# A change to a kernel

A Trainium2 kernel in raw Bass. Each change is traced through the code before it is run; then its result is given, and at the end why.

## The inputs

From the reference program:

~~~python
D_MODEL = 1024
BATCH = 1
SEQ = 512
DEPTH = 2
CHUNK = 64
LEFT_CHUNKS = 8
BAND_CHUNKS = LEFT_CHUNKS + 1
BAND_LEN = BAND_CHUNKS * CHUNK
HEAD_DIM = 64
MIX_A_WIDTH = D_MODEL // 2
MIX_B_WIDTH = D_MODEL - MIX_A_WIDTH
A_HEADS = MIX_A_WIDTH // HEAD_DIM
MAX_REL = 2 * CHUNK
SSM_GROUP = 16
SSM_GROUPS = MIX_B_WIDTH // SSM_GROUP
SSM_STATE = 64
DT_MIN = 1e-3
DT_MAX = 1e-1
C_WIDTH = D_MODEL
C_HEADS = C_WIDTH // HEAD_DIM
SB_BLOCK = 128
D_FF = -(-8 * D_MODEL // (3 * 256)) * 256
DEEPNORM_ALPHA = (2 * DEPTH) ** 0.25
DEEPNORM_BETA = (8 * DEPTH) ** -0.25
LN_EPS = 1e-5
N_EVEN = (DEPTH + 1) // 2
N_ODD = DEPTH // 2
EVEN_IN = 3 * MIX_A_WIDTH + MIX_B_WIDTH
ODD_IN = 3 * C_WIDTH
kernel_name = "hybrid_chunkattn_s5_stickbreak_deepnorm"
~~~

The reference program's inputs, by name, type and shape:

~~~text
x: float32 [1, 512, 1024]
even_w_in: float32 [1, 1024, 2048]
even_rel_bias: float32 [1, 8, 257]
ssm_lambda_re: float32 [1, 32, 64]
ssm_lambda_im: float32 [1, 32, 64]
ssm_b_re: float32 [1, 32, 64, 16]
ssm_b_im: float32 [1, 32, 64, 16]
ssm_c_re: float32 [1, 32, 16, 64]
ssm_c_im: float32 [1, 32, 16, 64]
ssm_d: float32 [1, 32, 16]
ssm_log_dt: float32 [1, 32]
ssm_glu_w: float32 [1, 512, 512]
ssm_glu_b: float32 [1, 512]
even_w_out: float32 [1, 1024, 1024]
odd_w_in: float32 [1, 1024, 3072]
odd_w_out: float32 [1, 1024, 1024]
ffn_w1: float32 [2, 1024, 2816]
ffn_w3: float32 [2, 1024, 2816]
ffn_w2: float32 [2, 2816, 1024]
ln_mix_g: float32 [2, 1024]
ln_mix_b: float32 [2, 1024]
ln_ffn_g: float32 [2, 1024]
ln_ffn_b: float32 [2, 1024]
~~~

## The kernel

This version passes the check below. Parts that the changes do not touch are left out, as marked.

~~~python
import math
from contextlib import ExitStack
import numpy as np
import concourse.bass as bass
from concourse import mybir
P = 128
D = 1024
S = 512
KT = D // P
NT = S // P
DFF = 2816
FT = DFF // P
WA = 512
AT = WA // P
# ... lines 15 to 20 left out
G, GI, PS = 32, 16, 64
PAIRS = G // 2
GQ = G // AT
PQ = PAIRS // AT
L = P // GI
NC = S // L
# ... lines 27 to 30 left out
WB = 1024
RAW = 3
WS = 5
# ... lines 34 to 39 left out
JOINED = 6
# ... lines 41 to 63 left out
def build(nc, x, even_w_in, rel, lam_re, lam_im, b_re, b_im, c_re, c_im, d_skip, log_dt, glu_w, glu_b,
          even_w_out, odd_w_in, odd_w_out, w1, w3, w2, ln_mix_g, ln_mix_b, ln_ffn_g, ln_ffn_b, out):
    loads, load_of, users = [], [], []
# ... lines 67 to 72 left out
    def tiles_of(w, r0, c0, cols, n):
        return w[r0:r0 + n * P, c0:c0 + cols].rearrange("(k p) n -> p k n", p=P)
    def row_tiles(w, r0, c0, cols):
        block_of(tiles_of(w, r0, c0, cols, WB // cols))
    ewi, ewo = even_w_in[0], even_w_out[0]
    owi, owo = odd_w_in[0], odd_w_out[0]
# ... lines 79 to 97 left out
    P1, P4, P2, P5, P6, P7, P3 = range(7)
    HALF0, HALF1, FULL = "half 0", "half 1", "full"
    BATCHES = JOINED // 2
    G_ORDER = [16, 17] + list(range(2 * JOINED, FREE_TILES)) + list(range(18, FT))
    G_PLAIN = len(G_ORDER)
# ... lines 103 to 110 left out
    UNITS = [[unit_of(name) for name in order.split()] + [(FULL, (j,)) for j in range(G_PLAIN - tail, G_PLAIN)]
             for order, tail in zip(OUT_ORDER, TAILS)]
    JOINT = [[unit for unit in row if unit[0] not in (HALF0, HALF1, FULL)] for row in UNITS]
    GS = 7 * BATCHES
    SUMS = ("3t", "1t", "2t", "4t"), ("1s", "3s", "N", "L")
    def ffn_blocks(layer):
# ... lines 117 to 125 left out
        for kind, part in UNITS[layer]:
# ... lines 127 to 136 left out
            elif kind in (P2, P4):
                if part not in lower_left:
                    lower_left[part] = len(loads)
                    loads.append(tiles_of(w2[layer], (JOINED + 2 * part) * P, 0, S, 2))
                    users.append([])
                users[lower_left[part]].append(len(load_of))
                load_of.append(lower_left[part])
            else:
# ... lines 145 to 152 stand in the diff
        feature_tile(owi, D + m * P)
    OOUT = len(load_of)
    for k in range(KT):
        row_tiles(owo, k * P, 0, D)
    ffn_blocks(1)
    NBLK = len(load_of)
    def passed(b):
        return sum(b >= f + 2 * FT for f in FFN)
    def paired(b):
        return any(f + PLAIN_BLOCKS <= b < f + 2 * FT for f in FFN)
    def ordinary(n):
        return n - 2 * SEVENS * passed(n)
    def slot(b):
        return (b + (PRODUCT_SLOTS - 2 * SEVENS) * passed(b)) % WS
    def raw_slot(b):
# ... lines 168 to 173 stand in the diff
        return out_first(layer) + len(UNITS[layer])
    def out_block(layer, kind, b):
        return out_first(layer) + UNITS[layer].index((kind, b))
    def joint_upto(layer, kind, b):
        return layer * GS + JOINT[layer].index((kind, b)) + 1
# ... lines 179 to 220 left out
    with ctx:
# ... lines 222 to 224 left out
        def put(name, shape, dt=F32, off=None):
            o = at[0] if off is None else off
            t = nc.alloc_sbuf_tensor_at(name, shape, dt, offset=o)
            size = (4 * int(np.prod(shape[1:])) + 31) // 32 * 32
            if off is None:
                at[0] += size
            return t, o + size
        def fixed(name, shape, dt=F32):
            return put(name, shape, dt)[0]
        raw = fixed("raw", [P, RAW, WB])
        whi = fixed("whi", [P, WS, WB], F32R)
        wlo = fixed("wlo", [P, WS, WB], F32R)
        x_region = at[0]
        xhi = fixed("xhi", [P, KT, S], F32R)
        xlo = fixed("xlo", [P, KT, S], F32R)
        arena = at[0]
        t1, o = put("t1", [P, JOINED, S], F32, x_region)
        t2a, _ = put("t2a", [P, 2, S], F32, o)
        t3, o = put("t3", [P, JOINED, S], F32, x_region + 4 * S * KT)
        t2b, _ = put("t2b", [P, 2, S], F32, o)
        h = fixed("h", [P, NT, D])
        g_region = at[0]
# ... lines 247 to 249 left out
        g_full, _ = put("g_full", [P, FT, S], F32, g_region + 4 * FT * S)
# ... lines 251 to 254 left out
        t_full, _ = put("t_full", [P, 4, KT // 2, 2 * P], F32, o)
# ... lines 256 to 263 left out
        sg = fixed("sg", [P, 2, S])
# ... lines 265 to 316 left out
        y8, _ = put("y8", [P, L, GQ // 2 * GI], F32, e[0])
        uP = even("uP", [P, L, NC])
        kept, _ = put("kept", [P, S], F32, e[0])
# ... lines 320 to 338 left out
        assert o <= win_at + 4 * 4 * PQ * P
        ohi, o = put("ohi", [P, KT // 2, S], F32R, g_region)
        olo, o = put("olo", [P, KT // 2, S], F32R, o)
        oqk_hi, o = put("oqk_hi", [P, 2, 2, S], F32R, o)
        oqk_lo, o = put("oqk_lo", [P, 2, 2, S], F32R, o)
        ov, o = put("ov", [P, NT, D], F32, o)
        keep, o = put("keep", [P, 2, 2 * S], F32, o)
# ... lines 346 to 351 stand in the diff
        gk_dram = nc.dram_tensor("gk_scratch", (AT, P, P), F32, kind="Internal").ap()
        rel_dram = nc.dram_tensor("rel_scratch", (A_HEADS, 5 * P), F32, kind="Internal").ap()
        def sem(name):
            return ctx.enter_context(nc.semaphore(name))
        w_landed = [sem(f"w_landed{i}") for i in range(RAW)]
        w_hi, w_lo, w_used = sem("w_hi"), sem("w_lo"), sem("w_used")
        first_hi, first_lo = sem("first_hi"), sem("first_lo")
        x_landed = [sem(f"x_landed{i}") for i in range(NT)]
        lam_landed, b_landed, c_landed, rel_landed, glub_landed, d_landed = (
            sem(n) for n in ("lam_landed", "b_landed", "c_landed", "rel_landed", "glub_landed", "d_landed"))
        const_ready, const_zero = sem("const_ready"), sem("const_zero")
        turned, x_hi, x_ready = sem("turned"), sem("x_hi"), sem("x_ready")
        proj_out, v_out = sem("proj_out"), sem("v_out")
        dt_ready, m_ready, mag_ready, arg_ready, trig_ready, count_ready, ramp_ready, angle_done, angle_ready = (
            sem(n) for n in ("dt_ready", "m_ready", "mag_ready", "arg_ready", "trig_ready", "count_ready", "ramp_ready",
                             "angle_done", "angle_ready"))
        pl_ready, pl_turned, c_turned, par_out = (
            sem(n) for n in ("pl_ready", "pl_turned", "c_turned", "par_out"))
        u_stored, gk_stored, bd_ready = sem("u_stored"), sem("gk_stored"), sem("bd_ready")
        u_landed = [sem(f"u_landed{i}") for i in range(AT)]
        toep_landed = sem("toep_landed")
        wn_ready, cx_ready, gk_ready, xs_ready, decay_ready = (
            sem(n) for n in ("wn_ready", "cx_ready", "gk_ready", "xs_ready", "decay_ready"))
        ssm_done = sem("ssm_done")
        ssm_out = [sem(f"ssm_out{i}") for i in range(2)]
        tables_ready, pool_self = sem("tables_ready"), sem("pool_self")
        phases_ready = sem("phases_ready")
        relext_ready, rel_stored = sem("relext_ready"), sem("rel_stored")
        bias_landed = [sem(f"bias_landed{i}") for i in range(2)]
        s_done, s_biased, s_exp, p_ready, pt_done, pt_out, pv_done, ao_hi, ao_out = (
            sem(n) for n in ("s_done", "s_biased", "s_exp", "p_ready", "pt_done", "pt_out",
                             "pv_done", "ao_hi", "ao_out"))
        ao_kept = sem("ao_kept")
        y_gelu, y_hi, y_ready, glu_done, glu_sig, ob_ready, ob_hi, mix_b = (
            sem(n) for n in ("y_gelu", "y_hi", "y_ready", "glu_done", "glu_sig", "ob_ready", "ob_hi", "mix_b"))
        acc_half = sem("acc_half")
        acc_done, var_ready, std_ready, h_ready, h_last, lnp_landed, h_landed = (
            sem(n) for n in ("acc_done", "var_ready", "std_ready", "h_ready", "h_last", "lnp_landed", "h_landed"))
        silu_ready, g_ready, g_hi, g_lo = (sem(n) for n in ("silu_ready", "g_ready", "g_hi", "g_lo"))
        joint_hi, joint_lo, g_sum, t_sum, part_read = (
            sem(n) for n in ("joint_hi", "joint_lo", "g_sum", "t_sum", "part_read"))
        t_landed = [sem(f"t_landed{b}") for b in range(BATCHES)]
        x_sum, t_hi, t_lo = sem("x_sum"), sem("t_hi"), sem("t_lo")
# ... lines 395 to 401 stand in the diff
        omix_hi, omix = sem("omix_hi"), sem("omix")
        early_done, early_added = sem("early_done"), sem("early_added")
        dve_self, act_self = sem("dve_self"), sem("act_self")
        out_stored = sem("out_stored")
# ... lines 406 to 433 left out
        def run_ends(runs):
            return [m for m, _, end in runs if end == KT]
        EARLY_K = KT // 2
        MIX_AT = {6: 0, 9: 1, 12: 2, 15: 3, 20: 4, 21: 5, 23: 6}
        EARLY_AT = {20: (0, 1), 21: (2, 3), 22: (4, 5), 23: (6,), 24: (7,)}
        EARLY_BANK = (6, 7, 6, 7, 6, 6, 6, 7)
        def bank_added(i):
            return max([j + 1 for j in range(i) if EARLY_BANK[j] == EARLY_BANK[i]], default=0)
# ... lines 442 to 448 stand in the diff
            return [run for run in runs if run[0] < 2 * KT]
        def oqk_ends(n):
            return [m for m, _, end in oqk_runs(n) if end == KT]
        MAG_, AR_, AI_, F_, E_, _, TH8_, TURN8_ = range(8)
        def scratch(k):
            return ps[0:PAIRS, 6 + k // 4, k % 4 * P:(k % 4 + 1) * P]
        angles, turns = psf[:, 4 * S:4 * S + PAIRS * NC], psf[:, 0:PAIRS * NC]
# ... lines 456 to 467 left out
        def raw_of(b):
            if b < AT:
                return raw[:, raw_slot(b), :].rearrange("p (k g i) -> p k i g", k=KT, i=GI)
            return raw[:, raw_slot(b), :]
        def by_channel(w):
            return w.rearrange("p (k i g) -> p k i g", k=KT, i=GI)
# ... lines 474 to 485 left out
        def kept_of(i, part, parts=1):
# ... lines 487 to 500 left out
        def g_part(kind, b):
            if kind == P5:
                return gt[:, b % 2, :].rearrange("p (k n) -> p k n", k=2)
            k0 = 2 * b + (JOINED if kind in (P2, P4) else 0)
            return g_full[:, k0:k0 + 2, 2 * P * (kind in (P7, P4)):2 * P * (kind in (P7, P4)) + 2 * P]
        def joint_part(t, layer, kind, b):
            e = 2 * JOINT[layer].index((kind, b)) % (2 * JOINED)
# ... lines 508 to 513 stand in the diff
            eng = nc.sync
            issued = [0]
            def weights_upto(n):
                while issued[0] < len(loads) and users[issued[0]][0] < n:
                    r = issued[0]
                    b = users[r][0]
                    last = users[r - RAW][-1] if r >= RAW else -1
                    if last >= 0 and not paired(last):
                        sp_.wait_ge(w_lo, ordinary(last + 1))
                        for layer in range(2):
                            if out_first(layer) <= last < out_end(layer):
                                kind, part = UNITS[layer][last - out_first(layer)]
                                if kind == P1:
                                    sp_.wait_ge(t_sum, max(t_sum_upto(layer, f"{n}t{part}") for n in (1, 2)))
                                if kind in (P2, P4):
                                    sp_.wait_ge(t_sum, t_sum_upto(layer, f"4t{part}"))
                    if last >= 0 and paired(last):
                        layer = passed(last)
# ... lines 532 to 537 stand in the diff
                    issued[0] += 1
                    for layer in range(2):
                        if out_first(layer) <= b < out_end(layer):
# ... lines 541 to 546 stand in the diff
                    eng.dma_start(store[:, 2 * b:2 * b + 2, :], tiles_of(w2[layer], k0 * P, S, S, 2)).then_inc(t_landed[b], 16)
            xt = x[0].rearrange("(t p) d -> t p d", p=P)
            eng.dma_start(pl[:, 7, :], lam_re[0].rearrange("(a b) p -> a (b p)", b=2)).then_inc(lam_landed, 16)
            eng.dma_start(pl[:, 8, :], lam_im[0].rearrange("(a b) p -> a (b p)", b=2)).then_inc(lam_landed, 16)
# ... lines 551 to 573 left out
            def store_u(q):
                sp_.wait_ge(proj_out, q + 1)
# ... lines 576 to 661 left out
        def _(pool):
# ... lines 663 to 678 left out
            def first_lower(half):
                if half:
                    pool.wait_ge(w_hi, 1)
# ... lines 682 to 684 left out
                eng.tensor_tensor(by_channel(wlo[:, 0, :])[:, cols], raw_of(0)[:, cols],
                                  by_channel(whi[:, 0, :].bitcast(F32))[:, cols], ALU.subtract).then_inc(
                                      w_lo if half else first_lo, 1)
            def lower_upto(n):
                while split[0] < min(n, NBLK):
                    b = split[0]
                    pool.wait_ge(w_hi, ordinary(b + 1))
# ... lines 692 to 698 stand in the diff
                own[0] += 1
                ins.then_inc(pool_self, 1)
                pool.wait_ge(pool_self, own[0])
            def sum_of_products(o_, a, b, c, d, op, signal, value):
                n = int(np.prod(o_.shape[1:]))
                t0, t1 = (gt[:, k, 0:n].rearrange("p (a b c) -> p a b c", b=o_.shape[2], c=GI) for k in range(2))
# ... lines 705 to 707 left out
                eng.tensor_tensor(o_, t0, t1, op).then_inc(signal, 1)
# ... lines 709 to 718 left out
            def build_out(q, half):
# ... lines 720 to 722 left out
                lo = half * (L // 2)
# ... lines 724 to 756 left out
            def norm(n, f):
                lower_upto(f + 2)
            def plain_lowers(layer):
# ... lines 760 to 767 left out
                split[0] = out_end(layer)
            norm(0, FFN[0])
            plain_lowers(0)
            pool.wait_ge(g_ready, FT)
            pool.wait_ge(joint_lo, max(joint_upto(0, P5, b) for b in range(BATCHES)))
            pool.wait_ge(g_sum, max(g_sum_upto(0, f"N{b}") for b in range(BATCHES)))
            eng.memset(newest, 1.0).then_inc(const_zero, 1)
# ... lines 775 to 782 stand in the diff
                    lower_upto(min(OQK + m + WS + 1, OOUT + WS))
            lower_upto(OOUT + WS)
            norm(2, FFN[1])
            plain_lowers(1)
            norm(3, NBLK)
        @block.scalar
        def _(act):
# ... lines 790 to 792 left out
            def slot_free(b):
                if b >= WS and paired(b - WS):
                    layer = passed(b) - 1
                    act.wait_ge(half_used, layer * PRODUCTS + min(
                        PRODUCTS, 2 * (PRODUCT_SLOTS + b - FFN[layer] - 2 * FT + 1) - HALVES))
                elif b >= WS:
                    act.wait_ge(w_used, ordinary(b - WS + 1))
# ... lines 800 to 809 stand in the diff
                ins.then_inc(act_self, 1)
                act.wait_ge(act_self, own[0])
            def first_upper(half):
                if half == 0:
                    act.wait_ge(w_landed[0], 16)
                cols = slice(half * KT // 2, (half + 1) * KT // 2)
                eng.copy(by_channel(whi[:, 0, :])[:, cols], raw_of(0)[:, cols]).then_inc(w_hi if half else first_hi, 1)
            def upper_x(n, t):
                act.wait_ge(turned, NT * n + t + 1)
                c = turned_at(n, t)
                eng.copy(xhi[:, :, t * P:(t + 1) * P],
                         psf[:, c:c + D].rearrange("p (k n) -> p k n", k=KT)).then_inc(x_hi, 1)
# ... lines 822 to 837 left out
            def project_out(n, dst, scale=None):
                act.wait_ge(w_used, ordinary((n if n < AT else n + 4) + 1))
# ... lines 840 to 891 left out
            def qk_out(n):
# ... lines 893 to 977 left out
            def glu_gate(m):
                if m % 2:
                    act.wait_ge(w_used, ordinary(GLU + m // 2 + 1))
# ... lines 981 to 997 left out
            glu_upper(2)
            glu_upper(3)
            def norm(n, f):
# ... lines 1001 to 1017 stand in the diff
                def t_upper(j):
                    act.wait_ge(x_sum, 4 * layer + (0, 2, 1, 3)[j] + 1)
                    eng.copy(thi[:, j], t_full[:, j]).then_inc(t_hi, 1)
                def plain_gate(m):
                    c = layer * FT + m
                    act.wait_ge(w_used, ordinary(f + (2 * m if m < PLAIN else m + PLAIN) + 1))
                    if m >= 2:
                        act.wait_ge(g_ready, c - 1)
                    eng.activation(sg[:, m % 2, :], ps[:, 2 * (m % 2), :], ACT.Silu).then_inc(silu_ready, 1)
                def half_upper(s):
# ... lines 1028 to 1030 left out
                    if s < HALVES:
                        act.wait_ge(w_used, ordinary(last_plain + 1 - WS + s // 2 + 1))
                    else:
                        act.wait_ge(half_used, layer * PRODUCTS + s - HALVES + 1)
                    if p in SUM_ORDER:
                        act.wait_ge(w_sum, sums_upto(layer, i, {P5: P6, P6: P3}.get(p, p)))
                        src = ps[:, SUM_BANK[p], :] if p in SUM_BANK else own_sum(p)
                    else:
                        b_ = pair_block(layer, i, p == P4)
                        act.wait_ge(*landed(b_))
                        src = raw_part(b_, p != P1)
                    eng.copy(whi_half[:, half_slot(layer, s), :], src).then_inc(half_hi, 1)
                def keep_p1(i):
                    g = layer * SEVENS + i
                    act.wait_ge(half_used, products_upto(layer, i, P1))
# ... lines 1046 to 1059 left out
                def joint_upper(kind, b):
# ... lines 1061 to 1069 left out
                    hi = joint_part(gsh, layer, kind, b)
# ... lines 1071 to 1074 left out
                def out_upper(u):
                    kind, part = UNITS[layer][u]
                    b_ = out_first(layer) + u
# ... lines 1078 to 1132 left out
                rounded[0] = out_end(layer)
            for k in range(KT):
                upper_upto(EOUT + k)
            upper_upto(FFN[0])
            norm(0, FFN[0])
# ... lines 1138 to 1152 stand in the diff
                if n >= 2:
                    act.wait_ge(k_ready, segments_upto(n - 1))
                eng.activation(piece_cols(keep[:, n % 2], w), z_of(n), ACT.Sigmoid, scale=-1.0).then_inc(keep_ready, 1)
                act.wait_ge(keep_ready, n + 1)
# ... lines 1157 to 1164 left out
            def oqk_outs(n):
                act.wait_ge(w_used, ordinary(OQK + n + 1))
                if n >= 4 and n % 2 == 0:
                    act.wait_ge(z_done, 3 * (n // 2 - 1))
                hi = oqk_hi[:, n // 2 % 2, n % 2, :]
                if n % 2 == 0:
                    eng.mul(hi, ps[:, qk_bank(n), :], QSCALE).then_inc(qk_hi, 1)
                else:
                    eng.copy(hi, ps[:, qk_bank(n), :]).then_inc(qk_hi, 1)
            def pair_out(j):
# ... lines 1175 to 1177 left out
                eng.copy(sg[:, j % 2, :], ps[:, 7, :]).then_inc(o_out, 1)
            def mix_upper(j):
                act.wait_ge(o_out, j + 1)
                if j >= EARLY_K:
                    act.wait_ge(w_used, ordinary(OOUT))
# ... lines 1183 to 1208 left out
        def _(dve):
# ... lines 1210 to 1219 left out
            def tt(o_, a, b, op):
                return eng.tensor_tensor(o_, a, b, op)
# ... lines 1222 to 1228 left out
            def products4(a_r, a_i, b_r, b_i, n, shape, held=t4):
                v4 = [t[:, 0:n] if len(shape) == 1 else
# ... lines 1231 to 1236 left out
            def cmul(o_r, o_i, a_r, a_i, b_r, b_i, n, shape):
                v4 = products4(a_r, a_i, b_r, b_i, n, shape, table4)
# ... lines 1239 to 1373 left out
            def rotate(q, part):
# ... lines 1375 to 1398 left out
                if part == 2:
                    settle()
                    v4 = products4(zr[:], zi[:], fr_, fi_, PQ * NC, (PQ, NC))
# ... lines 1402 to 1490 left out
            def norm(n):
                dve.wait_ge(lnp_landed, 32 * (n + 1))
                def both(t):
                    return psf[:, 2 * t * S:2 * (t + 1) * S]
                def statistics(t):
                    def residual(o_, rows):
                        link(eng.scalar_tensor_tensor(out=o_, in0=rows, scalar=ALPHA if n == 0 else 1.0, in1=o_,
                                                      op0=ALU.mult, op1=ALU.add))
                    if t < NT - 1:
                        dve.wait_ge(acc_done, (NT - 1) * n + t + 1)
                        residual(both(t), h[:, t, :])
                    for c in range(2):
                        if t == NT - 1:
                            if c == 0:
                                dve.wait_ge(acc_half, n + 1)
                            else:
                                dve.wait_ge(w_used, ordinary((EOUT + KT, out_end(0), OOUT + KT, out_end(1))[n]))
                            residual(ps[:, 2 * t + c, :], h[:, t, c * S:(c + 1) * S])
                        count(eng.bn_stats(stats[:, t, c, :], ps[:, 2 * t + c, :]))
                    settle()
                    link(eng.bn_aggr(mv[:, t, :], stats[:, t].rearrange("p a b -> p (a b)")))
                    eng.tensor_scalar(lns[:, t, 0:1], mv[:, t, 1:2], EPS, None, ALU.add).then_inc(var_ready, 1)
                def centre(t):
                    link(eng.scalar_tensor_tensor(out=both(t), in0=both(t), scalar=mv[:, t, 0:1],
                                                  in1=lnp[:, 0, :], op0=ALU.subtract, op1=ALU.mult))
                    dve.wait_ge(std_ready, NT * n + t + 1)
                    link(eng.reciprocal(lns[:, t, 2:3], lns[:, t, 1:2]))
                    for c in range(2 if n == 3 and t == NT - 1 else 1):
                        cols = slice(c * S, (c + 1) * S) if n == 3 and t == NT - 1 else slice(0, D)
                        eng.scalar_tensor_tensor(out=h[:, t, cols], in0=both(t)[:, cols], scalar=lns[:, t, 2:3],
                                                 in1=lnp[:, 1, cols], op0=ALU.mult, op1=ALU.add).then_inc(
                                                     h_ready if t < NT - 1 else h_last, 1)
                for t in range(NT):
                    statistics(t)
                    if n < 3 and t == 2:
                        lower_x(n + 1, 1)
                    centre(t)
                    if n < 3 and t == 1:
                        lower_x(n + 1, 0)
                if n < 3:
                    lower_x(n + 1, 2)
                    lower_x(n + 1, 3)
            def ffn(layer):
# ... lines 1534 to 1624 left out
                def joint_lower(kind, b):
                    dve.wait_ge(joint_hi, joint_upto(layer, kind, b))
                    lo, hi = (joint_part(t, layer, kind, b) for t in (gsl, gsh))
# ... lines 1628 to 1639 left out
                def out_lower(u):
                    b_ = out_first(layer) + u
# ... lines 1642 to 1664 left out
                def t_sums(name, b):
                    upper = raw[:, raw_slot(out_block(layer, P1, b)), :].rearrange("p (k n) -> p k n", k=2)
# ... lines 1667 to 1677 left out
                    if name == "4t":
                        b_ = out_block(layer, P4, b)
# ... lines 1680 to 1732 left out
                dve.wait_ge(w_lo, ordinary(out_first(layer) + FIRST_UNITS))
                for u in range(FIRST_UNITS, len(UNITS[layer])):
# ... lines 1735 to 1737 left out
                    out_lower(u)
                    sums(SUMS_BEHIND[layer].get(u, ""))
            dve.wait_ge(h_landed, 16 * NT)
# ... lines 1741 to 1746 stand in the diff
                dve.wait_ge(keep_ready, n + 1)
                if n >= 2:
                    dve.wait_ge(wt_done, n - 1)
# ... lines 1750 to 1768 left out
            def qk_lower(n):
                dve.wait_ge(qk_hi, n + 1)
                hi = oqk_hi[:, n // 2 % 2, n % 2, :].bitcast(F32)
                lo = oqk_lo[:, n // 2 % 2, n % 2, :]
                eng.scalar_tensor_tensor(out=lo, in0=ps[:, qk_bank(n), :], scalar=QSCALE if n % 2 == 0 else 1.0, in1=hi,
                                         op0=ALU.mult, op1=ALU.subtract).then_inc(qk_out, 1)
            for n in range(LEAD):
                qk_lower(n)
            def mix_lower(j):
                dve.wait_ge(omix_hi, j + 1)
                hi, lo = (ohi, olo) if j < EARLY_K else (xhi, xlo)
                tt(lo[:, j, :], sg[:, j % 2, :], hi[:, j, :].bitcast(F32), ALU.subtract).then_inc(omix, 1)
            def early_add(i):
                t, half = EARLY[i]
                c = slice(half * S, (half + 1) * S)
                if i < len(EARLY) - 1:
                    dve.wait_ge(early_done, i + 1)
                else:
                    dve.wait_ge(w_used, ordinary(OOUT + EARLY_K))
# ... lines 1788 to 1794 stand in the diff
                if 0 <= n < PIECES:
                    stick_weights(n)
                for m in oqk_ends(n):
# ... lines 1798 to 1813 left out
        def _(pe):
# ... lines 1815 to 1819 left out
            def feature_major(b, o_, hi, lo, nk=KT, col=0, cols=P, ready=None):
                pe.wait_ge(w_lo, ordinary(b + 1))
# ... lines 1822 to 1829 left out
            def token_rows(b, k, r, width, hi, lo, t, bank, n_half, start, stop, half0=0):
                open_ = any(out_first(layer) <= b < out_end(layer) for layer in range(2))
                c = slice(t * P, (t + 1) * P)
                for half in range(half0, half0 + n_half):
                    w = slice(r * width + half * S, r * width + half * S + S)
                    o_ = ps[:, bank + half, :]
                    eng.matmul(o_, hi[:, k, c], whi[:, slot(b), w], start=start, stop=False, skip_group_check=open_)
                    eng.matmul(o_, hi[:, k, c], wlo[:, slot(b), w], start=False, stop=False, skip_group_check=open_)
                    mm = eng.matmul(o_, lo[:, k, c], whi[:, slot(b), w], start=False, stop=stop, skip_group_check=open_)
                return mm
            def three_wide(o_, x_hi_, x_lo_, w_hi_, w_lo_, start, stop):
                eng.matmul(o_, x_hi_, w_hi_, start=start, stop=False, skip_group_check=True)
                eng.matmul(o_, x_hi_, w_lo_, start=False, stop=False, skip_group_check=True)
                return eng.matmul(o_, x_lo_, w_hi_, start=False, stop=stop, skip_group_check=True)
# ... lines 1844 to 1938 left out
            def ssm_products(steps):
                for q, s in steps:
# ... lines 1941 to 1952 left out
                    if s == 2:
# ... lines 1954 to 1956 left out
                        for g in range(GQ):
                            a, b = g // 2, g % 2
                            rows = slice(b * PS, (b + 1) * PS)
                            for part, w in enumerate((winr, wini)):
                                o_ = bank[rows, part * PQ * NC + a * NC:part * PQ * NC + (a + 1) * NC]
# ... lines 1962 to 2125 left out
            def overlapped(n, parts):
                pe.wait_ge(x_ready, NT * n + 2)
                for i, part in enumerate(parts):
                    part(0)
                    if i in (1, 2):
                        turn_normed(n, i + 1)
                pe.wait_ge(x_ready, NT * (n + 1))
                for part in parts:
                    part(1)
            def ffn(layer):
# ... lines 2136 to 2154 left out
                def seventh(i, p):
# ... lines 2156 to 2168 left out
                    if p in (P2, P5):
                        row = p == P5
# ... lines 2171 to 2181 left out
                    o_ = (p1p6 if p in (P1, P6) else p2p3 if p in (P2, P3) else p5p7)(i)[:, half * 2 * P:(half + 1) * 2 * P]
# ... lines 2183 to 2203 left out
                def joint(u):
# ... lines 2205 to 2210 left out
                    hi, lo = (joint_part(t, layer, kind, part) for t in (gsh, gsl))
# ... lines 2212 to 2219 left out
                def plain_half(u):
# ... lines 2221 to 2224 left out
                    if half:
                        pe.wait_ge(part_read, max(read_upto(layer, p) for p in (P5, P7)))
                    for ts in ((2, 3), (0, 1)):
                        if u == 0 and ts == (0, 1):
                            pe.wait_ge(g_ready, (layer + 1) * FT)
# ... lines 2230 to 2236 left out
                    mm.then_inc(w_used, 1)
                def plain_full(u):
                    pe.wait_ge(w_lo, ordinary(first + u + 1))
                    ready(u)
                    pe.wait_ge(part_read, max(read_upto(layer, p) for p in (P5, P7)))
                    for t in range(NT):
                        mm = token_rows(first + u, G_ORDER[units[u][1][0]], 0, D, ghi, glo, t, 2 * t, 2, False, False)
                    mm.then_inc(w_used, 1)
                for u in range(len(units) - TAILS[layer]):
                    kind = units[u][0]
                    if kind in (HALF0, HALF1):
                        plain_half(u)
                    elif kind == FULL:
                        plain_full(u)
                    else:
                        joint(u)
# ... lines 2253 to 2275 stand in the diff
                    if n > 1:
# ... lines 2277 to 2284 stand in the diff
                for k in range(k0, k1):
                    mm = three(ps[:, qk_bank(n), :], wh[:, k], wl[:, k], xhi[:, k, :], xlo[:, k, :], k == 0,
                               k == KT - 1)
                if k1 == KT:
                    mm.then_inc(w_used, 1)
            def stick_scores(n):
                p = n // 3
                if n % 3 == 0:
                    pe.wait_ge(qk_out, 2 * p + 2)
# ... lines 2294 to 2327 left out
            def early_part(i):
                t, half = EARLY[i]
                if i == 0:
                    pe.wait_ge(omix, EARLY_K)
                    pe.wait_ge(qk_out, 2 * KT)
# ... lines 2333 to 2336 left out
                for k in range(EARLY_K):
                    b = OOUT + k
                    if i == 0:
                        pe.wait_ge(w_lo, ordinary(b + 1))
                    c, w = slice(t * P, (t + 1) * P), slice(half * S, (half + 1) * S)
                    eng.matmul(ps[:, EARLY_BANK[i], :], ohi[:, k, c], whi[:, slot(b), w], start=k == 0, stop=False)
                    eng.matmul(ps[:, EARLY_BANK[i], :], ohi[:, k, c], wlo[:, slot(b), w], start=False, stop=False)
                    mm = eng.matmul(ps[:, EARLY_BANK[i], :], olo[:, k, c], whi[:, slot(b), w], start=False,
                                    stop=k == EARLY_K - 1)
                    if i == len(EARLY) - 1 and k < EARLY_K - 1:
                        mm.then_inc(w_used, 1)
# ... lines 2348 to 2354 stand in the diff
                    m, _, end = runs.pop(0)
                    oqk(m, 0, SCORES_BEHIND)
                    runs = [(m, SCORES_BEHIND, end)]
# ... lines 2358 to 2374 left out
            def mix_wanted(k):
                pe.wait_ge(omix, k + 1)
                pe.wait_ge(w_lo, ordinary(OOUT + k + 1))
# ... lines 2378 to 2403 left out
def kernel(**inputs):
# ... lines 2405 to 2408 left out
    for name in _INS:
        a = np.ascontiguousarray(inputs[name])
        arrays[f"in_{name}"] = a
        args.append(nc.dram_tensor(f"in_{name}", a.shape, mybir.dt.from_np(a.dtype), kind="ExternalInput").ap())
# ... lines 2413 to 2416 left out
~~~

## The check

Each version is built for the chip and then run in the instruction-level simulator with its race detector on. The run must end, and the outputs must be finite and agree with the reference within bounds. A version can fail by a data race, a semaphore race, a deadlock, NaN or inf, wrong values, a read of memory that it has not written, or a refusal by the build. The simulator fills memory that was never written with NaN and refuses most reads of bytes that still belong to an earlier tile.

## Change 1, to the kernel above

~~~diff
--- before.py
+++ after.py
@@ -145,8 +145,15 @@
                 load_of.append(None)
     ffn_blocks(0)
     OV = len(load_of)
-    for k in range(KT):
-        row_tiles(owi, k * P, 2 * D, D)
+    V_UNITS = [(p, part) for p in (P1, P2, P4, P7, P6, P5, P3) for part in range(2)]
+    V_END = OV + len(V_UNITS)
+    V_SUMS = [(P7, 0), (P7, 1), (P5, 0), (P6, 0), (P5, 1), (P6, 1), (P4, 0), (P4, 1)]
+    for p, part in V_UNITS:
+        if p in (P1, P2, P3):
+            k0 = 2 * part + (0 if p == P1 else KT // 2)
+            row_tiles(owi, k0 * P, 2 * D + S * (p == P3), S)
+        else:
+            load_of.append(None)
     OQK = len(load_of)
     for m in range(KT):
         feature_tile(owi, m * P)
@@ -168,6 +175,14 @@
         return load_of[b] % RAW
     def landed(b):
         return w_landed[load_of[b] % RAW], 16 * (load_of[b] // RAW + 1)
+    def v_block(p, part):
+        return OV + V_UNITS.index((p, part))
+    def v_used(p, part=1):
+        return ordinary(v_block(p, part) + 1)
+    def summed(b):
+        return OV <= b < V_END and load_of[b] is None
+    def v_sum_upto(p, part):
+        return V_SUMS.index((p, part)) + 1
     def out_first(layer):
         return FFN[layer] + 2 * FT
     def out_end(layer):
@@ -346,6 +361,16 @@
         wq, o = put("wq", [P, 2, 2 * S], F32, o)
         wT, o = put("wT", [P, 2, NT, S], F32, o)
         assert o <= g_region + 2 * 4 * FT * S, o - g_region
+        s_hi, o = put("s_hi", [P, 3, KT // 2, 2 * P], F32R, g_region)
+        s_lo, o = put("s_lo", [P, 3, KT // 2, 2 * P], F32R, o)
+        xf, o = put("xf", [P, KT, 2 * P], F32, o)
+        assert o <= g_region + 4 * S * 16
+        v1, o = put("v1", [P, 2, 2, S], F32, g_region + 4 * S * 24)
+        v2, o = put("v2", [P, 2, 2, S], F32, o)
+        v3, o = put("v3", [P, 2, 2, S], F32, o)
+        v4, o = put("v4", [P, 2, 2, S], F32, o)
+        s_full, o = put("s_full", [P, 2, KT // 2, 2 * P], F32, o)
+        assert o <= g_region + 2 * 4 * FT * S
         ps = ctx.enter_context(nc.psum_tensor("ps", [P, 8, S], F32))
         psf = ps[:].rearrange("p b n -> p (b n)")
         u_dram = nc.dram_tensor("u_scratch", (AT, P, S), F32, kind="Internal").ap()
@@ -395,7 +420,10 @@
         w_sum, half_hi, plain_lo, sum_lo, half_used = (
             sem(n) for n in ("w_sum", "half_hi", "plain_lo", "sum_lo", "half_used"))
         p1_kept, base_ready, middle, row_full = (sem(n) for n in ("p1_kept", "base_ready", "middle", "row_full"))
-        ov_done, ov_out, qk_hi, qk_out = (sem(n) for n in ("ov_done", "ov_out", "qk_hi", "qk_out"))
+        ov_out, qk_hi, qk_out = (sem(n) for n in ("ov_out", "qk_hi", "qk_out"))
+        right_landed = [sem(f"right_landed{part}") for part in range(2)]
+        v_sum, xf_ready, s_sum, s_rounded, s_lowered, v_first, v_kept, v_added = (
+            sem(n) for n in ("v_sum", "xf_ready", "s_sum", "s_rounded", "s_lowered", "v_first", "v_kept", "v_added"))
         z_done, beta_ready, keep_ready, k_ready, w_ready, wt_done, wt_act, wt_dve, opv_done, o_out, newest_ready = (
             sem(n) for n in ("z_done", "beta_ready", "keep_ready", "k_ready", "w_ready", "wt_done", "wt_act",
                              "wt_dve", "opv_done", "o_out", "newest_ready"))
@@ -442,7 +470,11 @@
         EARLY = [(t, half) for t in range(NT) for half in range(2)]
         LEAD = 2
         SCORES_BEHIND = 3
-        OV_ORDER = (3, 0, 1, 2)
+        S_ORDER = (P7, P6, P5, P3)
+        V_BANK = {P1: 0, P2: 0, P4: 2, P7: 0, P6: 0, P5: 4, P3: 4}
+        V_FIRST = (P1, P7, P6, P5)
+        V_ADDS = ([(P4, 0), (P4, 1), (P7, 0), (P7, 1)] + [(P6, t) for t in range(2) for _ in range(3)]
+                  + [(P5, 0), (P5, 1), (P3, 0), (P3, 1)])
         def oqk_runs(n):
             p, r = divmod(n + 1, 3)
             runs = (((2 * p + 2, 0, 5),), ((2 * p + 2, 5, 8), (2 * p + 3, 0, 3)), ((2 * p + 3, 3, 8),))[r]
@@ -508,6 +540,16 @@
             return t[:, e:e + 2, :]
         def out_banks(kind):
             return {P1: (5, 7), P6: (5, 7), P7: (5, 7), P5: (1, 3), P3: (1, 3), P4: (4, 6), P2: (0, 2)}[kind]
+        def s_part(t, p):
+            return t[:, S_ORDER.index(p) % 3]
+        def v_store(p, part):
+            return {P5: v1, P6: v2, P7: v3, P4: v4}[p][:, part]
+        def source_of(b):
+            if summed(b):
+                return v_store(*V_UNITS[b - OV]).rearrange("p k n -> p (k n)")
+            return raw_of(b)
+        def v_added_upto(p, t):
+            return max(i + 1 for i, add in enumerate(V_ADDS) if add == (p, t))
         block = ctx.enter_context(nc.Block())
         @block.sync
         def _(sp_):
@@ -532,6 +574,9 @@
                         i, row = divmod(last - FFN[layer] - PLAIN_BLOCKS, 2)
                         sp_.wait_ge(w_sum, sums_upto(layer, i, SUM_ORDER[-1]))
                         sp_.wait_ge(plain_lo, plain_lowers_upto(layer, i, P4 if row else P2))
+                    if OV <= last < V_END and V_UNITS[last - OV][0] != P3:
+                        p, part = V_UNITS[last - OV]
+                        sp_.wait_ge(v_sum, v_sum_upto(P5 if p == P1 else P4, part))
                     src = loads[r]
                     dst = raw[:, r % RAW, :].rearrange("p (k n) -> p k n", k=src.shape[1])
                     eng.dma_start(dst, src).then_inc(w_landed[r % RAW], 16)
@@ -541,6 +586,14 @@
                             kind, part = UNITS[layer][b - out_first(layer)]
                             if kind == P1:
                                 load_right(layer, part)
+                    if b == out_end(0) - 1:
+                        load_right_columns()
+            def load_right_columns():
+                sp_.wait_ge(joint_lo, GS)
+                for part in range(2):
+                    for k0, p in ((0, P5), (KT // 2, P6)):
+                        eng.dma_start(v_store(p, part), tiles_of(owi, (k0 + 2 * part) * P, 2 * D + S, S, 2)).then_inc(
+                            right_landed[part], 16)
             def load_right(layer, b):
                 sp_.wait_ge(half_used, products_upto(layer, SEVENS - 1, P1 if b < 2 else P3))
                 for k0, store in ((JOINED + 2 * b, t3), (2 * b, t1)):
@@ -692,7 +745,7 @@
                     hi, lo = whi[:, slot(b), :].bitcast(F32), wlo[:, slot(b), :]
                     if b < AT:
                         hi, lo = by_channel(hi), by_channel(lo)
-                    eng.tensor_tensor(lo, raw_of(b), hi, ALU.subtract).then_inc(w_lo, 1)
+                    eng.tensor_tensor(lo, source_of(b), hi, ALU.subtract).then_inc(w_lo, 1)
                     split[0] += 1
             own = [0]
             def link(ins):
@@ -775,8 +828,33 @@
             pool.wait_ge(const_zero, 3)
             eng.affine_select(out=newest, in_=newest, compare_op=ALU.is_equal, fill=0.0, base=S - P - 1,
                               pattern=[[-1, S]], channel_multiplier=1).then_inc(newest_ready, 1)
+            def v_sums(p, part):
+                upper, lower = (raw[:, raw_slot(v_block(q, part)), :].rearrange("p (k n) -> p k n", k=2) for q in (P1, P2))
+                t1_, t2_, t3_, t4_ = (v_store(q, part) for q in (P5, P6, P7, P4))
+                if p == P7:
+                    pool.wait_ge(right_landed[part], 32)
+                    pool.wait_ge(w_used, ordinary(out_first(0) + max(
+                        u for u, unit in enumerate(UNITS[0]) if unit[0] == HALF1) + 1))
+                    o_, a, b_ = t3_, t2_, t1_
+                if p == P5:
+                    pool.wait_ge(*landed(v_block(P1, part)))
+                    pool.wait_ge(v_sum, v_sum_upto(P7, part))
+                    o_, a, b_ = t1_, t1_, upper
+                if p == P6:
+                    pool.wait_ge(v_sum, v_sum_upto(P5, part))
+                    o_, a, b_ = t2_, t2_, t1_
+                if p == P4:
+                    pool.wait_ge(*landed(v_block(P2, part)))
+                    pool.wait_ge(v_sum, v_sum_upto(P6, part))
+                    o_, a, b_ = t4_, lower, t2_
+                eng.tensor_tensor(o_, a, b_, ALU.subtract).then_inc(v_sum, 1)
+            v_sums(P7, 0)
+            v_sums(P7, 1)
             pool.wait_ge(w_lo, ordinary(out_end(0)))
-            norm(1, OV)
+            lower_upto(OV + 1)
+            for p, part in V_SUMS[2:]:
+                v_sums(p, part)
+            lower_upto(V_END)
             lower_upto(OQK + LEAD + 4)
             for n in range(PIECES):
                 for m in oqk_ends(n):
@@ -800,10 +878,13 @@
             def upper_upto(n):
                 while rounded[0] <= min(n, NBLK - 1):
                     b = rounded[0]
-                    act.wait_ge(*landed(b))
+                    if summed(b):
+                        act.wait_ge(v_sum, v_sum_upto(*V_UNITS[b - OV]))
+                    else:
+                        act.wait_ge(*landed(b))
                     slot_free(b)
                     hi = whi[:, slot(b), :]
-                    eng.copy(by_channel(hi) if b < AT else hi, raw_of(b)).then_inc(w_hi, 1)
+                    eng.copy(by_channel(hi) if b < AT else hi, source_of(b)).then_inc(w_hi, 1)
                     rounded[0] += 1
             def link(ins):
                 own[0] += 1
@@ -1001,17 +1082,41 @@
                 def std(t):
                     act.wait_ge(var_ready, NT * n + t + 1)
                     eng.activation(lns[:, t, 1:2], lns[:, t, 0:1], ACT.Sqrt).then_inc(std_ready, 1)
+                def keep_x(t):
+                    eng.copy(xf[:, :, t * P:(t + 1) * P],
+                             psf[:, 2 * t * S:2 * t * S + D].rearrange("p (k n) -> p k n", k=KT)).then_inc(xf_ready, 1)
                 for t in range(NT - 1):
                     if n < 3 and t == 2:
                         upper_x(n + 1, 0)
+                        if n == 1:
+                            keep_x(0)
                         upper_x(n + 1, 1)
                     std(t)
                 upper_upto(f + 3)
+                if n == 1:
+                    keep_x(1)
+                    keep_first(0)
                 std(NT - 1)
-                if n < 3:
+                if n == 1:
+                    keep_first(1)
+                    upper_x(2, 2)
+                    upper_upto(f + 4)
+                    upper_x(2, 3)
+                elif n < 3:
                     upper_upto(f + 4)
                     upper_x(n + 1, 2)
                     upper_x(n + 1, 3)
+            def keep_first(t):
+                if t == 0:
+                    act.wait_ge(v_first, 1)
+                else:
+                    act.wait_ge(w_used, v_used(P1))
+                eng.copy(sg[:, t, :], ps[:, V_BANK[P1] + t, :]).then_inc(v_kept, 1)
+            def s_upper(p):
+                act.wait_ge(s_sum, S_ORDER.index(p) + 1)
+                if p == P3:
+                    act.wait_ge(w_used, v_used(P7))
+                eng.copy(s_part(s_hi, p), s_full[:, S_ORDER.index(p) % 2]).then_inc(s_rounded, 1)
             def ffn(layer):
                 f = FFN[layer]
                 last_plain = f + PLAIN_BLOCKS - 1
@@ -1138,15 +1243,17 @@
             ffn(0)
             upper_upto(OV)
             norm(1, OV)
-            for k in range(KT):
-                upper_upto(OV + k)
+            upper_upto(v_block(P7, 0))
+            s_upper(P7)
+            s_upper(P6)
+            upper_upto(v_block(P7, 1))
+            act.wait_ge(w_used, v_used(P2))
+            eng.copy(ov[:, 0:2, 0:S], ps[:, V_BANK[P2]:V_BANK[P2] + 2, :]).then_inc(ov_out, 1)
+            upper_upto(v_block(P6, 0))
+            s_upper(P5)
+            upper_upto(v_block(P5, 0))
+            s_upper(P3)
             upper_upto(OQK + 3)
-            for i, t in enumerate(OV_ORDER):
-                if i < NT - 1:
-                    act.wait_ge(ov_done, i + 1)
-                else:
-                    act.wait_ge(w_used, ordinary(OV + KT))
-                eng.copy(ov[:, t, :], psf[:, 2 * t * S:2 * (t + 1) * S]).then_inc(ov_out, 1)
             def stick_gates(n):
                 w = PIECE_W[n % 3]
                 act.wait_ge(z_done, n + 1)
@@ -1741,6 +1848,56 @@
             norm(0)
             ffn(0)
             norm(1)
+            def rows_late(k0):
+                return psf[:, 4 * S:8 * S].rearrange("p (t k n) -> p k t n", t=2, k=KT)[:, k0:k0 + KT // 2]
+            def s_of(i):
+                return s_full[:, i].rearrange("p k (t n) -> p k t n", t=2)
+            def first_rows(k0):
+                return xf[:, k0:k0 + KT // 2, :]
+            def s_lower(p):
+                dve.wait_ge(s_rounded, S_ORDER.index(p) + 1)
+                tt(s_part(s_lo, p), s_full[:, S_ORDER.index(p) % 2], s_part(s_hi, p).bitcast(F32),
+                   ALU.subtract).then_inc(s_lowered, 1)
+            def v_add(o_, a, p, t, op=ALU.add):
+                if p in V_FIRST and t == 0:
+                    dve.wait_ge(v_first, V_FIRST.index(p) + 1)
+                else:
+                    dve.wait_ge(w_used, v_used(p))
+                tt(o_, a, ps[:, V_BANK[p] + t, :], op).then_inc(v_added, 1)
+            def own_adds(p, t):
+                dve.wait_ge(v_added, v_added_upto(p, t))
+            def v_of(t, half):
+                return ov[:, t, half * S:(half + 1) * S]
+            dve.wait_ge(xf_ready, 2)
+            tt(s_of(0), first_rows(0).rearrange("p k (t n) -> p k t n", t=2), rows_late(0), ALU.subtract).then_inc(s_sum, 1)
+            dve.wait_ge(s_sum, 1)
+            tt(s_of(1), rows_late(KT // 2), s_of(0), ALU.subtract).then_inc(s_sum, 1)
+            s_lower(P7)
+            s_lower(P6)
+            dve.wait_ge(s_sum, 2)
+            dve.wait_ge(s_lowered, 1)
+            tt(s_full[:, 0], s_full[:, 1], first_rows(0), ALU.add).then_inc(s_sum, 1)
+            dve.wait_ge(v_kept, 2)
+            for t in range(2):
+                v_add(v_of(2 + t, 0), sg[:, t, :], P4, t)
+            s_lower(P5)
+            dve.wait_ge(s_sum, 3)
+            dve.wait_ge(s_lowered, 2)
+            tt(s_full[:, 1], first_rows(KT // 2), s_full[:, 1], ALU.subtract).then_inc(s_sum, 1)
+            for t in range(2):
+                v_add(v_of(t, 1), sg[:, t, :], P7, t, ALU.subtract)
+            s_lower(P3)
+            for t in range(2):
+                own_adds(P7, t)
+                v_add(v_of(t, 1), v_of(t, 1), P6, t)
+                own_adds(P4, t)
+                v_add(v_of(2 + t, 0), v_of(2 + t, 0), P6, t)
+                v_add(v_of(2 + t, 1), sg[:, t, :], P6, t)
+            for t in range(2):
+                own_adds(P6, t)
+                v_add(v_of(2 + t, 1), v_of(2 + t, 1), P5, t)
+            for t in range(2):
+                v_add(v_of(t, 1), v_of(t, 1), P3, t)
             def stick_weights(n):
                 w = PIECE_W[n % 3]
                 gate, part = keep[:, n % 2], wq[:, n % 2]
@@ -1788,7 +1945,7 @@
                 eng.scalar_tensor_tensor(out=h[:, t, c], in0=h[:, t, c], scalar=ALPHA, in1=ps[:, EARLY_BANK[i], :],
                                          op0=ALU.mult, op1=ALU.add).then_inc(early_added, 1)
             dve.wait_ge(newest_ready, 1)
-            dve.wait_ge(w_used, ordinary(OV))
+            dve.wait_ge(w_used, ordinary(V_END))
             for b in range(2):
                 link(eng.memset(wq[:, b, 2 * S - 1:], 0.0))
             for n in range(-1, PIECES + 1):
@@ -2253,23 +2410,47 @@
                 place = {u: G_ORDER[units[u][1][0]] for u in range(len(units) - TAILS[layer], len(units))}
                 last_blocks(first, len(units), TAILS[layer], ghi, glo, 2 * layer + 1, ready, place)
             ffn(0)
-            def v_part(k):
+            def v_unit(p, part):
                 def run(half):
-                    if half == 0:
-                        pe.wait_ge(w_lo, ordinary(OV + k + 1))
-                    for t in (2 * half, 2 * half + 1):
-                        mm = token_rows(OV + k, k, 0, D, xhi, xlo, t, 2 * t, 2, k == 0, k == KT - 1)
                     if half:
-                        mm.then_inc(w_used, 1)
+                        return
+                    b = v_block(p, part)
+                    pe.wait_ge(w_lo, ordinary(b + 1))
+                    if p == P1:
+                        pe.wait_ge(xf_ready, 1)
+                    if p == P4:
+                        pe.wait_ge(xf_ready, 2)
+                    if p == P5:
+                        pe.wait_ge(s_sum, 2)
+                    if p == P7:
+                        pe.wait_ge(ov_out, 1)
+                    if p in S_ORDER:
+                        pe.wait_ge(s_lowered, S_ORDER.index(p) + 1)
+                    for t in range(2):
+                        if p == P2:
+                            pe.wait_ge(v_kept, t + 1)
+                        if p in (P6, P3):
+                            pe.wait_ge(v_added, v_added_upto(P7 if p == P6 else P5, t))
+                        for r in range(2):
+                            k = 2 * part + r
+                            if p in S_ORDER:
+                                c = slice(t * P, (t + 1) * P)
+                                hi, lo = (s_part(x_, p)[:, k, c] for x_ in (s_hi, s_lo))
+                            else:
+                                row = t + (2 if p == P4 else 0)
+                                c = slice(row * P, (row + 1) * P)
+                                hi, lo = (x_[:, k + (0 if p == P1 else KT // 2), c] for x_ in (xhi, xlo))
+                            w = slice(r * S, (r + 1) * S)
+                            mm = three_wide(ps[:, V_BANK[p] + t, :], hi, lo, whi[:, slot(b), w], wlo[:, slot(b), w],
+                                            k == 0 and p not in (P2, P6, P3), k == KT // 2 - 1)
+                        if t:
+                            mm.then_inc(w_used, 1)
+                        elif part and p in V_FIRST:
+                            mm.then_inc(v_first, 1)
                 return run
-            overlapped(2, [v_part(k) for k in range(KT // 2)])
-            for k in range(KT // 2, KT - 1):
-                for half in range(2):
-                    v_part(k)(half)
-            pe.wait_ge(w_lo, ordinary(OV + KT))
-            for i, t in enumerate(OV_ORDER):
-                token_rows(OV + KT - 1, KT - 1, 0, D, xhi, xlo, t, 2 * t, 2, False, True).then_inc(
-                    w_used if i == NT - 1 else ov_done, 1)
+            overlapped(2, [v_unit(p, part) for p, part in V_UNITS[0:4]])
+            for p, part in V_UNITS[4:]:
+                v_unit(p, part)(0)
             def oqk(n, k0=0, k1=KT):
                 b = OQK + n
                 if k0 == 0:
@@ -2277,8 +2458,6 @@
                         pe.wait_ge(qk_out, n - 1)
                         if n % 2 == 0 and n >= 6:
                             pe.wait_ge(o_out, n // 2 - 2)
-                    else:
-                        pe.wait_ge(ov_out, 1)
                     pe.wait_ge(w_lo, ordinary(b + 1))
                 wh = whi[:, slot(b), :].rearrange("p (k n) -> p k n", k=KT)
                 wl = wlo[:, slot(b), :].rearrange("p (k n) -> p k n", k=KT)
@@ -2348,7 +2527,7 @@
                 mm.then_inc(w_used if i == len(EARLY) - 1 else early_done, 1)
             for n in range(LEAD):
                 oqk(n)
-            pe.wait_ge(ov_out, NT)
+            pe.wait_ge(v_added, len(V_ADDS))
             for n in range(-1, PIECES + 1):
                 runs = oqk_runs(n)
                 if n == -1:
~~~

### Trace

1. Hunks in order.
- Block list: the 8 V blocks become 14 `V_UNITS`; P1, P2 and P3 load, the other 8 are `None`.
- Helpers `v_block`, `v_used`, `summed`, `v_sum_upto`.
- SBUF: `s_hi`, `s_lo`, `xf` from `g_region`; `v1`..`v4`, `s_full` from S-tile 24.
- Semaphores: `ov_done` removed; `right_landed`, `v_sum`, `xf_ready`, `s_sum`, `s_rounded`, `s_lowered`, `v_first`, `v_kept`, `v_added` added.
- Constants `S_ORDER`, `V_BANK`, `V_FIRST`, `V_ADDS`; views `s_part`, `v_store`, `source_of`.
- Sync: `v_sum` wait before a raw slot is reused; `load_right_columns` fills v1, v2.
- Pool: `v_sums`, lowers from `source_of`.
- Act: `keep_x`, `keep_first`, `s_upper`, one `ov` copy.
- DVE: sums and `v_add`; `w_used` wait moves to `V_END`.
- PE: `v_unit`; `oqk` loses `pe.wait_ge(ov_out, 1)`; the later wait becomes `v_added` 14.

2. Space, in S-tiles of 2048 bytes. `s_hi` 3·4·256·4 = 12288, `s_lo` the same, `xf` 8192: 32768, equal to `4 * S * 16`. v1..v4 take tiles 24-39, `s_full` 40-43, ending at 44 = 2·FT. Both asserts hold. `ohi`, `olo`, `oqk_hi`, `oqk_lo` take tiles 0-15, `ov` 16-23, so `ov` is clear of the new names. `xf` aliases `oqk_lo` and half of `oqk_hi`; these are first written after `w_used` passes OQK, when every DVE read of `xf` has fed `s_sum` 4.

3. Arithmetic. A11, A12 are `first_rows(0)`, `first_rows(4)`; A21, A22 are `rows_late`. t1 = B12−B11, t3 = B22−B12, t2 = B22−t1, t4 = B21−t2. s0 = A11−A21, s1 = A22−s0, then s1+A11. Is the third sum right? Winograd needs S1 = A21+A22 with S2 = S1−A11. The code's s1 = A22−A11+A21 = S2, and S2+A11 = A21+A22 = S1. The fourth is A12−S2 = S4. Products: P7 = S3·T3, P6 = S2·T2, P5 = S1·T1, P3 = S4·B22. P4 here is A22·(B21−T2), so C21 = P1+P4+P6+P7, C12 = P1+P6+P5+P3, C22 = P1+P6+P7+P5.

4. Banks against step 3. P2 accumulates on P1 in banks 0,1: C11 is copied to `ov[:, 0:2, 0:S]`. P7 restarts 0,1 and P6 accumulates, giving P7+P6. C21 = sg+P4+(P7+P6). P3 accumulates on P5 in banks 4,5. C12 = sg−P7+(P7+P6)+(P5+P3). C22 = sg+(P7+P6)+P5, read before P3 by `v_added_upto(P5, t)`. All four blocks match.

5. Where do the turned rows sit? `keep_x(t)` reads banks 2t, 2t+1 and `rows_late` banks 4-7; `turned_at` is left out. `keep_x(0)` follows `upper_x(2, 0)`'s `turned` wait. P1 part 0 writes banks 0,1 after `xf_ready` 1. Banks 2,3 are written by P4, after `xf_ready` 2. `lower_x` reads of these banks are covered by `pe.wait_ge(x_ready, NT * n + 2)` in `overlapped`.

6. `overlapped(2, V_UNITS[0:4])`: units (P1,0), turn 2 after (P1,1), turn 3 after (P2,0). (P2,0) waits `v_kept` 1, 2. Act order: `keep_first(0)` needs `v_first` 1, from (P1,1) t=0; `std(3)`; `keep_first(1)`. `upper_upto(f + 3)` before them needs blocks OV..OV+3 slot-free, released by ffn blocks. Pool's `lower_upto(OV + 1)` lowers only OV, then runs six sums, then the rest. Sum (P5,1) needs block OV+1 landed, (P4,1) block OV+3. With RAW = 3, the load of OV+3 reuses the slot of OV and waits `w_lo` OV+1 and `v_sum` 3: both come earlier in Pool's order. No cycle forms.

7. Concurrent PSUM readers during the norm. `keep_x(0)` on Act reads banks 0,1 while DVE runs `lower_x(2, 0)`, which presumably reads the same turned banks. The Trainium skill, PSUM — Partial Sum Buffer, states that a ScalarE read with a VectorE read of one bank collides. Order: `upper_x(2,0)` increments `x_hi`, DVE's `lower_x(2,0)` may start, and `keep_x(0)` issues next on Act with no wait. The body of `lower_x` is left out, so the overlap is possible but cannot be confirmed; the same holds for `keep_x(1)` against `lower_x(2, 1)`.

8. `rows_late` reads on DVE follow `norm(1)`'s `lower_x(2,2)`, `(2,3)`, whose waits imply the turns. P5 overwrites banks 4,5 after `s_sum` 2. `v_add` counts: P4 uses `v_used(P4)`; `v_first` counts P1, P7, P6, P5 = 1..4 in PE order. For t=0 the read of bank 0 overlaps only writes to other banks, such as bank 1.

9. P7 start on banks 0,1 waits `ov_out` 1, the only increment. P4's `stop` and the repeated `stop` use `skip_group_check=True`.

10. Removed wait in `oqk`. `oqk(0)` and `oqk(1)` now wait only `w_lo`, and write `ps[:, qk_bank(n), :]` straight after (P3,1); `v_added` 14 is waited afterwards. Known to PE by then: `v_added_upto(P5, 1)` = 12, so reads of banks 0-3 are done. Outstanding: the P3 adds on banks 4,5. In the passing code `ov_out` 1 freed only `OV_ORDER[0]` = 3, banks 6,7, so the first two use those banks. Their last readers are the `rows_late` sums, covered by `s_sum` 2, and `x_ready` 12. Closed.

11. `s_full` reuse. Third sum overwrites `s_full[:, 0]` after `s_lowered` 1, which follows `s_rounded` 1. Fourth overwrites slot 1 after `s_lowered` 2 and `s_sum` 3. `s_upper(P3)` reuses `s_hi` slot 0 after `v_used(P7)`; `s_lower(P3)` inherits this through `s_rounded` 4.

12. In-place adds. C12's final P3 add reads the P6 add (index 5, 8). `own_adds(P6, t)` waited 7 and 10, covering both. The P5 adds are covered alike.

13. `right_landed[part]` takes two DMAs and is waited at 32 only. v1, v2 lie in `g_full` tiles 2-9 (it starts at tile 22), behind `joint_lo` GS. v3 covers tiles 10-13, guarded by the HALF1 `w_used` wait; v4 (14-17) is written after `w_lo` reaches `out_end(0)`, and after Act's rounding of OV only. Which units read `ghi`, `glo` at tiles 16, 17 is on lines left out, as are the layouts of `ghi`, `glo`. Sum (P4,0) comes after the `w_used` wait of (P7,0), which holds for it too, but whether that wait covers these units cannot be read from the printed lines, so this stays open. `s_full` and `xf` are written after the norm's waits.

14. `keep`, `wq` start at tiles 24, 28. The `wq` memset waits `V_END`; `keep` follows `z_done`. Removal of Pool's `norm(1, OV)` drops only `lower_upto(OV + 2)`. Slot and `ordinary` formulas take any block count.

15. Forecast. The arithmetic, counts and space agree and no deadlock was found. Two possible races remain on unseen lines: `keep_x` beside `lower_x`, and v4 over the G region. Neither is shown certain. The riskiest printed access is `oqk(0)` without `ov_out`, closed by `pe.wait_ge(s_sum, 2)`. A pass is forecast, with a data race next.

Verdict before the run: it passes the check (chance of passing: 62 in 100).

### Result

The version failed with a data race.

~~~text
PsumBankConflict: PSUM bank conflict (core 0): DVE READ(ps) and the earlier Activation READ(ps) both use PSUM bank 0, partitions 0-31, and nothing orders them: the earlier instruction is Activation instruction #410 and engine DVE is only synchronized with Activation instructions through #409.
Prior Instruction I-2539 : ACT TensorCopy out=[dt.float32@xf_142_set:[[2048, 128], [256, 8], [1, 128]]] in=[dt.float32@ps_set:[[4096, 128], [1, 1024]]]  update:S[xf_ready]++1
Current Instruction I-5023 : DVE TensorTensor wait:S[x_hi]>=9 out=[dt.float32r@xlo_53_set:[[4096, 128], [512, 8], [1, 128]]] in=[dt.float32@ps_set:[[4096, 128], [1, 1024]], dt.float32@xhi_52_set:[[4096, 128], [512, 8], [1, 128]]] op=AluOpType.subtract  update:S[x_ready]++1
~~~

## Trying a fix

Step 7 found it: Activation #410, I-2539, is `keep_x(0)`. DVE's I-5023 waits `x_hi` 9, raised by `upper_x(2, 0)`, #409, so both may read bank 0. `keep_x(1)` has the same slip. Each `keep_x` must precede its `upper_x` and wait for `turned`.

~~~diff
--- before.py
+++ after.py
@@ -1084,16 +1084,18 @@
                     eng.activation(lns[:, t, 1:2], lns[:, t, 0:1], ACT.Sqrt).then_inc(std_ready, 1)
                 def keep_x(t):
+                    act.wait_ge(turned, NT * (n + 1) + t + 1)
                     eng.copy(xf[:, :, t * P:(t + 1) * P],
                              psf[:, 2 * t * S:2 * t * S + D].rearrange("p (k n) -> p k n", k=KT)).then_inc(xf_ready, 1)
                 for t in range(NT - 1):
                     if n < 3 and t == 2:
+                        if n == 1:
+                            keep_x(0)
                         upper_x(n + 1, 0)
                         if n == 1:
-                            keep_x(0)
+                            keep_x(1)
                         upper_x(n + 1, 1)
                     std(t)
                 upper_upto(f + 3)
                 if n == 1:
-                    keep_x(1)
                     keep_first(0)
                 std(NT - 1)
~~~

`x_hi` 9 and 10 now come after both reads of their banks on Act, so DVE's waits cover them. `turned` 9 and 10 order the copies after the turns, and the `xf_ready` counts stay 1 and 2. No new wait depends on Act's later work. The first fault may have hidden another, above all v4 over the G region, whose ordering against PE rests on left-out lines. Chance of passing: 73 in 100.

The patched version passed the check.

The run bears out that the patch cures the fault; it was not run on a chip, and the `keep_x(1)` move was not tested alone. Both reads now precede `x_hi` 9 and 10. It gives up an overlap: `upper_x` and DVE's low part start after the `xf` copy. "Each `keep_x` must precede its `upper_x`" is too strong: a wait in `keep_x` for `x_ready` 9 and 10 would also order the reads.

## Why change 1 failed

The rule that decides the case is the Trainium skill's, PSUM — Partial Sum Buffer: two engines on one bank and quadrant at once collide, reads against reads included. In the passing kernel `upper_x` was likely Act's only read of the turned rows there, and the `x_hi` that it raises held DVE back.

The chip does not order the two reads either: where they overlap, the skill page gives status 1004 and mostly wrong data to the readers.

The trace in hindsight. Step 7 named the pair and the rule, then left it open: "the overlap is possible but cannot be confirmed". The body of `lower_x` is left out, but the printed code pointed to its source. `upper_x` takes its value from `psf`; `qk_lower` forms its low part from `ps` after `qk_hi`; and `keep_x` exists because no other printed buffer holds the turned rows unsplit. Step 5 had already written "`lower_x` reads of these banks" as fact. The waits on `x_ready` and `xf_ready` that it lists do order PE's writes after those reads, but they bind PE, not Act against DVE.

Step 15 then ranked `oqk(0)` as the riskiest printed access, above a race that no printed wait closed.

The second suspicion, v4 over the G region in step 13, concerns code that is unchanged in the patched version; the race detector reported nothing there, so it was not a fault under this check. Step 2 also misplaced one alias: `s_hi` takes S-tiles 0-5, `s_lo` 6-11 and `xf` 12-15, so `xf` covers exactly `oqk_lo`, while `oqk_hi` (8-11) lies over `s_lo`. This has no part in the failure. The tile totals, the `V_ADDS` indices and the product algebra hold.

To carry over. When a change adds a ScalarE or VectorE access to a PSUM bank, even a read, look for what orders it against each access of another engine to the same bank and quadrant. It may stand before the instruction whose semaphore releases the other engine, or wait for the other engine's access to complete. Waits that hold back only the next TensorE write do not order a ScalarE read against a VectorE read.
